# A change to a kernel

A Trainium2 kernel in raw Bass. Each change is traced through the code before it is run; then its result is given, and at the end why.

## The inputs

From the reference program:

~~~python
D_MODEL = 1024
BATCH = 1
SEQ = 512
DEPTH = 1
DEC_BATCH = 8
DEC_SEQ = 4
PAST_LEN = 4096
PAGE_SIZE = 128
MLSTM_WIDTH = D_MODEL // 2
MLSTM_HEADS = 4
MLSTM_DK = MLSTM_WIDTH // MLSTM_HEADS
MLSTM_DV = MLSTM_WIDTH // MLSTM_HEADS
CONV_WIDTH = D_MODEL - MLSTM_WIDTH
CONV_KERNEL = 31
CONV_GROUPS = 8
MIX_WIDTH = MLSTM_WIDTH + CONV_WIDTH
CHUNK = 64
IN_COLS = 4 * MLSTM_WIDTH + 2 * MLSTM_HEADS + 2 * CONV_WIDTH
PEER_HEADS = 8
N_KEYS = 128
N_EXPERTS = N_KEYS * N_KEYS
PEER_TOPK = 16
PEER_KEY_DIM = 256
PEER_HALF = PEER_KEY_DIM // 2
PEER_BLOCK = 256
EPS = 1e-6
kernel_name = 'hymba_mlstm_conformer_peer_step'
_drawn_inputs = setup_inputs
def setup_inputs(seed: int = 0) -> dict:
    key = jax.random.key(seed)
    ks = jax.random.split(key, 24)
    f32 = jnp.float32
    nrm = lambda k, s: jax.random.normal(k, s, dtype=f32)
    x_prompt = nrm(ks[0], (BATCH, SEQ, D_MODEL))
    x_sample = nrm(ks[1], (DEC_BATCH, DEC_SEQ, D_MODEL))
    state_C = 0.1 * nrm(ks[2], (DEPTH, DEC_BATCH, MLSTM_HEADS, MLSTM_DK, MLSTM_DV))
    state_n = 0.5 * nrm(ks[3], (DEPTH, DEC_BATCH, MLSTM_HEADS, MLSTM_DK))
    state_m = nrm(ks[4], (DEPTH, DEC_BATCH, MLSTM_HEADS))
    state_conv = 0.5 * nrm(ks[5], (DEPTH, DEC_BATCH, CONV_KERNEL - 1, CONV_WIDTH))
    norm_mix = 1.0 + 0.02 * nrm(ks[6], (DEPTH, D_MODEL))
    w_in = nrm(ks[7], (DEPTH, D_MODEL, IN_COLS)) * D_MODEL ** -0.5
    b_i = 0.1 * nrm(ks[8], (DEPTH, MLSTM_HEADS))
    b_f = 3.0 + 0.5 * nrm(ks[9], (DEPTH, MLSTM_HEADS))
    b_gates = jnp.concatenate([b_i, b_f], axis=-1)
    w_dw = nrm(ks[10], (DEPTH, CONV_KERNEL, CONV_WIDTH)) * CONV_KERNEL ** -0.5
    b_dw = 0.02 * nrm(ks[11], (DEPTH, CONV_WIDTH))
    gn_gain = 1.0 + 0.02 * nrm(ks[12], (DEPTH, CONV_WIDTH))
    gn_bias = 0.02 * nrm(ks[13], (DEPTH, CONV_WIDTH))
    w_out = nrm(ks[14], (DEPTH, MIX_WIDTH, D_MODEL)) * MIX_WIDTH ** -0.5
    norm_ffn = 1.0 + 0.02 * nrm(ks[15], (DEPTH, D_MODEL))
    w_query = nrm(ks[16], (DEPTH, D_MODEL, PEER_HEADS * PEER_KEY_DIM)) * D_MODEL ** -0.5
    keys1 = nrm(ks[17], (DEPTH, PEER_HEADS, N_KEYS, PEER_HALF)) * PEER_HALF ** -0.5
    keys2 = nrm(ks[18], (DEPTH, PEER_HEADS, N_KEYS, PEER_HALF)) * PEER_HALF ** -0.5
    u_experts = nrm(ks[19], (DEPTH, N_EXPERTS, D_MODEL)) * D_MODEL ** -0.5
    v_experts = 0.1 * nrm(ks[20], (DEPTH, N_EXPERTS, D_MODEL))
    norm_final = 1.0 + 0.02 * nrm(ks[21], (D_MODEL,))
    return {'x_prompt': x_prompt, 'x_sample': x_sample,
            'state_C': state_C, 'state_n': state_n, 'state_m': state_m, 'state_conv': state_conv,
            'norm_mix': norm_mix, 'w_in': w_in, 'b_gates': b_gates, 'w_dw': w_dw, 'b_dw': b_dw,
            'gn_gain': gn_gain, 'gn_bias': gn_bias, 'w_out': w_out, 'norm_ffn': norm_ffn,
            'w_query': w_query, 'keys1': keys1, 'keys2': keys2, 'u_experts': u_experts,
            'v_experts': v_experts, 'norm_final': norm_final}
def setup_inputs(seed=0):
    import zlib
    import numpy as np
    out = dict(_drawn_inputs(seed))
    spreads = {}
    factors = {'b_dw': 3.539, 'gn_gain': 5.921, 'gn_bias': 7.27, 'norm_ffn': 8.0, 'norm_final': 2.741}
    for name, (base, spread) in spreads.items():
        noise = np.random.default_rng([zlib.crc32(name.encode()), seed]).standard_normal(out[name].shape)
        drawn = base * np.exp(spread * noise) if base else spread * noise
        out[name] = __import__('jax').numpy.asarray(drawn.astype(out[name].dtype))
    for name, factor in factors.items():
        out[name] = (out[name] * factor).astype(out[name].dtype)
    return out
~~~

## The kernel

This version passes the check below. Parts that the changes do not touch are left out, as marked.

~~~python
import concourse.bass as bass
from concourse import mybir
from contextlib import ExitStack
D = 1024
KC = D // 128
SEQ, NB, NT = 512, 8, 4
NS = NB * NT
H = 4
CC = 4
TAPS = 31
HIST = TAPS - 1
QC = 16
PH = 8
TOPK = 16
PICKS = PH * TOPK
EPS = 1e-6
NEG = -1e30
LOW = -3e38
PAIRS = [(0, 1, 16, 0), (1, 1, 8, 16), (2, 1, 5, 24), (3, 1, 4, 29), (4, 1, 3, 33), (5, 3, 2, 36), (8, 8, 1, 42)]
CAND = 50
ROWS = [NS, 128, 128, 128, 128]
IN = [(1, 0), (2, 3, 4)]
OUT = [(1,), (2, 3, 4, 0)]
IN_COL = [128, 0, 0, 128, 256]
OUT_COL = [384, 0, 0, 128, 256]
INW = [128 + NS, 384]
OUTW = [128, 384 + NS]
PROMPT_W = [128, 384]
ACT_W = 384 + NS
XN_SLOT = [3, 0, 1, 2, 0]
V_ROW = [1, 0, 0, 1, 2]
AO = [1, 0, 2, 3, 4]
ORDER = [1, 2, 0, 3, 4]
EO = [ORDER.index(t) for t in range(5)]
N_IN, N_OUT = 24, 8
N_W = N_IN + N_OUT + QC
W_SLOTS = 4
KINDS_IN = [("g", c) if h == 0 else ("a", c) for c in range(CC) for h in range(2)] + \
           [(kind, c) for kind in "kqov" for c in range(H)]
CONV_RUNS = [((0,), (1,), (2, 3)), ((0, 1), (2, 3))]
PART = 32
N_PICK = [PICKS * NS // 128] + [PICKS] * 4
FIRST = [sum(N_PICK[s] for s in ORDER[:EO[t]]) for t in range(5)]
TOTAL = sum(N_PICK)
N_PART = TOTAL // PART
LEAD = 44
RING_U, RING_V = 6, 6
EARLY_V = 3
MORE_U, MORE_V = 5, 6
EARLY_UNTIL = FIRST[2]
WIDER_AT = FIRST[0] - PART
def plan_gathers():
    plan, u = [], 0
    for n in range(TOTAL):
        while u < min(TOTAL, n + LEAD):
            plan.append(("u", u))
            u += 1
        plan.append(("v", n))
    return plan
PLAN = plan_gathers()
U_BEFORE = [sum(kind == "u" for kind, _ in PLAN[:PLAN.index(("v", n))]) for n in range(TOTAL)]
def place_gathers():
    base = RING_U + RING_V
    rings = {"u": list(range(RING_U)), "v": list(range(RING_U, base + EARLY_V))}
    more = base + EARLY_V
    taken, turn = {}, {"u": 0, "v": 0}
    place = {}
# ... lines 68 to 76 left out
        slot = rings[kind][turn[kind] % len(rings[kind])]
        turn[kind] += 1
        times, before = taken.get(slot, (0, None))
# ... lines 80 to 82 left out
PLACE = place_gathers()
N_SLOTS = RING_U + RING_V + EARLY_V + MORE_U + MORE_V
EARLY_LAST = max(n for (kind, n), (slot, _, _) in PLACE.items()
                 if kind == "v" and RING_U + RING_V <= slot < RING_U + RING_V + EARLY_V)
GATES_AT = {min(TOTAL - 1, PART * p + 38): p for p in range(N_PART)}
FINAL_AT = {U_BEFORE[FIRST[t] + N_PICK[t] - 1] + 10: t for t in ORDER[:-1]}
def tile_of(n):
    return next(t for t in range(5) if FIRST[t] <= n < FIRST[t] + N_PICK[t])
# ... lines 91 to 113 left out
BANKS = order_of_banks()
NORMS = {"first": [(0, slice(0, CC))], "sample": [(1, slice(0, CC))], "rest": [(2 + c, slice(c, c + 1)) for c in range(CC)]}
FIRST_V = 15
V_IN = [0, 1, 1, 2, 3, 3, 4, 5, 6]
V_ATT = [(6, 7, 8), (9, 10, 11), (12, 13, 14)]
V_OUT = [15, 15, 16, 16, 17, 17, 18, 18]
V_QUERY = [20, 21, 22, 23, 24, 25, 26, 28]
GATES_IN = [0] * 15 + [1] * 8 + [2]
GATES_ATT = [2, 2, 3]
GATES_OUT = 3
U_CONV = [3, 2]
U_ATT = [(74, 77), (81, 85, 89), (93, 96, 100)]
U_OUT = [102, 105, 108, 111, 114, 117, 120, 124]
U_ROUTE2 = [(0, 0, 0), (3, 3, 3), (4, 4, 4), (4, 4, 4)]
U_ROUTE0 = (4, 4, 4)
U_LATE = 0
class Steps:
    def __init__(self, engine, sem):
        self.engine, self.sem, self.n = engine, sem, 0
    def __call__(self, ins):
        self.n += 1
        ins.then_inc(self.sem, 1)
    def done(self, but=0):
        if self.n - but > 0:
            self.engine.wait_ge(self.sem, self.n - but)
def build(nc, a, o):
    f32, u32 = mybir.dt.float32, mybir.dt.uint32
    ALU, ACT, AX = mybir.AluOpType, mybir.ActivationFunctionType, mybir.AxisListType
    J = BANKS
    with ExitStack() as ctx:
        def sb(name, shape, dt=f32):
            return ctx.enter_context(nc.sbuf_tensor(name, shape, dt))
        def sem(name):
            return ctx.enter_context(nc.semaphore(name))
        def view(region_, at, **dims):
            n = 1
            for d in dims.values():
                n *= d
            flat = region_[:, at:at + n]
            if len(dims) == 1:
                return flat
            names = " ".join(dims)
            return flat.rearrange(f"p ({names}) -> p {names}", **dims)
        x = sb("x_res", [128, 5, D])
        xn = sb("x_normed", [128, 4, D])
        w_ring = sb("w_ring", [128, W_SLOTS * D])
        W = view(w_ring, 0, s=W_SLOTS, k=KC, n=128)
# ... lines 161 to 172 left out
        sigo = [view(sigo_flat, 0, h=H, n=w) for w in INW]
        SCORE = 4 * H * INW[0]
        us = view(region, 4608, c=CC, b=NB, w=HIST + NT)
        qry = [view(sigo_flat, 640, s=2, n=OUTW[0]), view(sigo_flat, 0, s=2, n=OUTW[1])]
        keys_flat = sb("keys_T", [128, QC * 128])
        keys = view(keys_flat, 0, c=QC, k=128)
        ring = sb("ring", [128, (RING_U + RING_V) * D])
        homes = [(ring, s * D) for s in range(RING_U + RING_V)] + [(None, s) for s in (1, 2, 3)] + \
                [(w_ring, s * D) for s in range(4)] + [(actT_flat, s * D) for s in range(3)] + \
                [(keys_flat, 0), (keys_flat, D), (sigo_flat, 0), (up_flat, 0)]
        slot = [xn[:, at, :] if t is None else t[:, at:at + D] for t, at in homes]
        Cs = [view(ring, (RING_U + h) * D, b=NB, e=128) for h in range(H)]
        qm = [view(ring, (RING_U + 4) * D + h * 256, n=256) for h in range(H)]
        vm = [view(ring, (RING_U + 5) * D, b=NB, e=128), view(xn[:, 2, :], 0, b=NB, e=128)]
        Cp = sb("C_prompt", [128, H, 128])
        gain = sb("gain", [128, D])
        rowsIF = sb("rows_if", [4, 2, 384])
        scratch = sb("scratch", [128, 2432])
        att = view(scratch, 0, h=H, n=128)
        num = view(scratch, 512, h=H, e=128)
        kw = view(scratch, 1024, h=H, e=128)
        R = view(scratch, 1536, k=7, n=128)[0:4]
        lf = scratch[0:4, 1536:1536 + 384]
# ... lines 196 to 251 left out
        ss = sb("sum_squares", [128, 3, 5])
        rstd = sb("rstd", [128, 3, 5])
        pp = [ctx.enter_context(nc.psum_tensor(f"pp{i}", [128, 512], f32)) for i in range(2)]
        pa = ctx.enter_context(nc.psum_tensor("pa", [128, 2048], f32))
        yps = ctx.enter_context(nc.psum_tensor("y", [128, D], f32))
        pM = pA = pa[:, 0:512]
        pK = pC = pa[:, 512:1024]
        pB, pS = pa[:, 1024:1536], pa[:, 1536:2048]
        y2 = pa[:, 0:1024]
        Y = [yps, yps, y2, y2, yps]
        DEC, DA, DB, DN = 16, 48, 52, 84
        ld_x = [sem(f"ld_x{t}") for t in range(5)]
        ld_gmix, ld_gates, ld_conv, ld_hist = sem("ld_gmix"), sem("ld_gates"), sem("ld_conv"), sem("ld_hist")
        ld_keys, ld_state, ld_gain, ld_gain_y = sem("ld_keys"), sem("ld_state"), sem("ld_gain"), sem("ld_gain_y")
        ld_gffn, gffn_turned, gffn_ready = sem("ld_gffn"), sem("gffn_turned"), sem("gffn_ready")
        w_land = [sem(f"w_land{s}") for s in range(W_SLOTS)]
# ... lines 268 to 276 left out
        att_b, att_a, att_c, att_done = sem("att_b"), sem("att_a"), sem("att_c"), sem("att_done")
        vm_ready, cs_new, cs_added = sem("vm_ready"), sem("cs_new"), sem("cs_added")
        hs_ready, den_read = sem("hs_ready"), sem("den_read")
        x_sums, sumsq2, rstd2, xn_ready = sem("x_sums"), sem("sumsq2"), sem("rstd2"), sem("xn_ready")
        spread_x = sem("spread_x")
        scores_read, picked, picked_v = sem("scores_read"), sem("picked"), sem("picked_v")
        land = [sem(f"land{s}") for s in range(N_SLOTS)]
        u_free, v_done = sem("u_free"), sem("v_done")
        z_act, z_ready = sem("z_act"), sem("z_ready")
        sumsq3, y_ready = sem("sumsq3"), sem("y_ready")
        out_s, out_p, out_y = sem("out_s"), sem("out_p"), sem("out_y")
        s_act, s_dve, s_pool = sem("s_act"), sem("s_dve"), sem("s_pool")
        N_CONST, C_IDENT = 21, 2
        def filled(eng, job):
            eng.wait_ge(pp_full, J[job] + 1)
        def evacuated(eng, job):
            eng.wait_ge(pp_free[J[job] % 2], J[job] // 2 + 1)
        def bank(job):
            return pp[J[job] % 2]
        def free(job):
            return pp_free[J[job] % 2]
        def weight_job(n):
            g, i = divmod(n, N_W)
            if i < N_IN:
                return "in", g, i
            return ("out", g, i - N_IN) if i < N_IN + N_OUT else ("query", g, i - N_IN - N_OUT)
        def group_of(t):
            return 0 if t < 2 else 1
        def score_of(t, c):
            if t == 0:
                return v_flat[:, c * 128:(c + 1) * 128]
            at = (SCORE if t == 1 else (t - 2) * QC * 128) + c * 128
            return region[:, at:at + 128]
        def parts_before(t):
            return FIRST[t] // PART
        def cols_of(t):
            return slice(IN_COL[t], IN_COL[t] + ROWS[t])
        def out_cols_of(t):
            return slice(OUT_COL[t], OUT_COL[t] + ROWS[t])
        def norm_cols(unit):
            return {"first": slice(0, 128), "sample": slice(128, 128 + NS), "rest": slice(0, 384)}[unit]
        block = ctx.enter_context(nc.Block())
        @block.sync
        def _(sp):
            def load_x(t):
                src = a["x_sample"] if t == 0 else a["x_prompt"][(t - 1) * 128:t * 128, :]
                sp.dma_start(x[0:ROWS[t], t, :], src).then_inc(ld_x[t], 16)
            def load_w(lo, hi):
                for n in range(lo, hi):
                    if n >= W_SLOTS:
                        sp.wait_ge(pp_full, J[weight_job(n - W_SLOTS)] + 1)
                    sp.dma_start(W[:, n % W_SLOTS, :, :], a["w_all"][n % N_W]).then_inc(w_land[n % W_SLOTS], 16)
            load_x(1)
            load_x(0)
            sp.dma_start(gmix[:, :], a["gain_mix"]).then_inc(ld_gmix, 16)
            load_w(0, 4)
            sp.wait_ge(consts, C_IDENT)
            for at in range(2):
# ... lines 335 to 337 left out
            for dst, name in ((wdw[:, :, :], "w_dw"), (bdw[:, :], "b_dw"), (gng[:, :], "gn_gain"),
                              (gnb[:, :], "gn_bias"), (m0[:, :], "state_m"), (nsm[:, :, :], "state_n")):
                sp.dma_start(dst, a[name]).then_inc(ld_conv, 16)
            sp.dma_start(gffn_rows, a["norm_ffn"].rearrange("o (k p) -> (o k) p", p=128)).then_inc(ld_gffn, 16)
            load_w(4, 8)
            sp.dma_start(us[:, :, :, 0:HIST], a["conv_hist"]).then_inc(ld_hist, 16)
            load_w(8, 14)
            for h in range(H):
                sp.dma_start(Cs[h], a["state_C"][:, h, :, :]).then_inc(ld_state, 16)
            load_w(14, 18)
            sp.wait_ge(us_ready, len(CONV_RUNS[0]))
            sp.wait_ge(ld_hist, 16)
            sp.dma_start(o["conv_s"], us[:, :, :, NT:NT + HIST]).then_inc(out_s, 16)
            sp.dma_start(gain[:, :], a["norm_ffn"].broadcast_to([128, D])).then_inc(ld_gain, 16)
            load_w(18, 24)
            sp.dma_start(keys_flat[:, :], a["keys_T"].rearrange("p c k -> p (c k)")).then_inc(ld_keys, 16)
            load_w(24, 32)
            load_x(2)
            load_x(3)
            load_x(4)
            load_w(32, N_W + 8)
            for h in range(H):
                sp.wait_ge(cs_added, h + 1)
                sp.dma_start(o["C_s"][:, h, :, :], Cs[h]).then_inc(out_s, 16)
            sp.dma_start(o["n_s"], nsm[:, :, :]).then_inc(out_s, 16)
            sp.dma_start(o["m_s"], m0[:, :]).then_inc(out_s, 16)
            load_w(N_W + 8, N_W + N_IN)
            load_w(N_W + N_IN, N_W + N_IN + 4)
            sp.wait_ge(u_ready, 5)
            sp.dma_start(o["conv_p"], up[:, :, 384:384 + HIST]).then_inc(out_p, 16)
            load_w(N_W + N_IN + 4, N_W + N_IN + N_OUT + 4)
            sp.wait_ge(att_done, 5)
            sp.dma_start(o["C_p"], Cp[:, :, :]).then_inc(out_p, 16)
            sp.dma_start(o["n_p"], npr[:, :]).then_inc(out_p, 16)
            sp.dma_start(o["m_p"], mprev[:, :]).then_inc(out_p, 16)
            sp.wait_ge(xn_ready, 3)
            for s in range(1, 4):
                sp.dma_start(xn[NS * s:NS * (s + 1), XN_SLOT[0], :], xn[0:NS, XN_SLOT[0], :]).then_inc(spread_x, 16)
            load_w(N_W + N_IN + N_OUT + 4, 2 * N_W)
            sp.wait_ge(xn_ready, 5)
            sp.dma_start(gain[:, :], a["norm_final"].broadcast_to([128, D])).then_inc(ld_gain_y, 16)
            for t in ORDER:
                sp.wait_ge(y_ready, EO[t] + 1)
                if t == 0:
                    sp.dma_start(o["y_s"], x[0:NS, 0, :]).then_inc(out_y, 16)
                    continue
                rows = o["y_p"][(t - 1) * 128:t * 128, :].rearrange("(q c) d -> c q d", c=4)
                for c in range(4):
                    sp.dma_start(rows[c], x[32 * c:32 * c + 32, t, :]).then_inc(out_y, 16)
            sp.wait_ge(out_y, 16 * (4 * 4 + 1))
            sp.wait_ge(out_s, 16 * 7)
            sp.wait_ge(out_p, 16 * 4)
        @block.gpsimd
        def _(pool):
            step = Steps(pool, s_pool)
            n_const = [0]
            def const(ins):
                n_const[0] += 1
                ins.then_inc(consts, 1)
# ... lines 397 to 451 left out
            for j in range(TAPS):
                tap = view(zcols[:, j % 2, :], 0, c=CC, b=NB, t=NT)
                w = wdw[:, :, j].unsqueeze(2).unsqueeze(3).broadcast_to(shape)
                step(pool.tensor_tensor(tap, us[:, :, :, j:j + NT], w, ALU.mult))
                step.done()
                so_far = out if j else bdw[:, :].unsqueeze(2).unsqueeze(3).broadcast_to(shape)
                step(pool.tensor_tensor(out, tap, so_far, ALU.add))
            step.done()
# ... lines 460 to 462 left out
            for kind, n in PLAN:
                s, times, before = PLACE[kind, n]
                t = tile_of(n)
                if kind == "u" and n % PART == 0:
                    parts += 1
                    pool.wait_ge(picked, parts)
                if kind == "v" and n % PART == 0 and t:
                    parts_v += 1
                    pool.wait_ge(picked_v, parts_v)
                if (kind, n) == ("v", 0):
                    pool.wait_ge(out_s, 16 * 7)
                    pool.wait_ge(sumsq1, 3)
                if (kind, n) == ("u", WIDER_AT):
                    filled(pool, ("score", 1, QC - 1))
                    pool.wait_ge(out_p, 16 * 4)
                if before and before[0] == "u":
                    pool.wait_ge(u_free, before[1] + 1)
                elif before:
                    pool.wait_ge(v_done, before[1] // 4 * 4 + 4)
                at = n % (8 * PART)
                rows = idx
                if kind == "v" and t:
                    rows = idxT
                    at = n
                pool.indirect_dma_start(
                    out=slot[s], out_offset=None, in_=a["u_experts"] if kind == "u" else a["v_experts"],
                    in_offset=bass.IndirectOffsetOnAxis(ap=rows[:, at:at + 1], axis=0)
                ).then_inc(land[s], 16)
        @block.tensor
        def _(pe):
            def job(name):
                n = J[name]
                if n >= 2:
                    pe.wait_ge(pp_free[n % 2], n // 2)
                return pp[n % 2]
            def transposes(name, rows, block_of, count):
                p = job(name)
                for i in range(count):
                    ins = pe.transpose(p[:, i * 128:i * 128 + rows], block_of(i), ident[0:rows, 0:rows])
                ins.then_inc(pp_full, 1)
            def weights(n):
                pe.wait_ge(w_land[n % W_SLOTS], 16 * (n // W_SLOTS + 1))
                return W[:, n % W_SLOTS, :, :]
            def by_columns(name, n, width):
                w = weights(n)
                p = job(name)
                for k in range(KC):
                    ins = pe.matmul(p[:, 0:width], w[:, k, :], actT[:, k, 0:width], start=(k == 0), stop=(k == KC - 1))
                ins.then_inc(pp_full, 1)
            def by_rows(name, n, tiles, cols):
                w = weights(n)
                p = job(name)
                for i, t in enumerate(tiles):
                    for k in range(KC):
                        ins = pe.matmul(p[0:ROWS[t], i * 128:(i + 1) * 128], actT[:, k, cols(t)], w[:, k, :],
                                        start=(k == 0), stop=(k == KC - 1))
                ins.then_inc(pp_full, 1)
# ... lines 520 to 539 left out
            def project_in(g, i):
                n = g * N_W + i
                if KINDS_IN[i][0] == "v":
                    by_rows(("in", g, i), n, IN[g], cols_of)
                else:
                    by_columns(("in", g, i), n, INW[g])
# ... lines 546 to 559 left out
            def variances(unit):
                g = 1 if unit == "rest" else 0
                for i, (count, chunks) in enumerate(NORMS[unit]):
                    pe.wait_ge(squared, count + 1)
                    p = job(("var", unit, i))
                    p = p[:, :].rearrange("p (c n) -> p c n", c=chunks.stop - chunks.start)
                    cols = norm_cols(unit)
                    n = cols.stop - cols.start
                    for c in range(chunks.start, chunks.stop):
                        ins = pe.matmul(p[:, c - chunks.start, 0:n], halves[:, :], ct[g][:, c, cols], start=True, stop=True)
                    ins.then_inc(pp_full, 1)
# ... lines 571 to 586 left out
            def from_sample_state(heads):
                if heads[0] == 0:
                    pe.wait_ge(ld_state, 16 * H)
                for h in heads:
                    for b in range(NB):
# ... lines 592 to 599 left out
            def from_state(t):
                for h in range(H):
                    pe.matmul(pB[:, h * 128:(h + 1) * 128], qT[1][:, h, cols_of(t)], Cp[:, h, :], start=True, stop=True)
                pe.wait_ge(att_e, AO[t] + 1)
                for h in range(H):
                    ins = pe.matmul(pS[:, DB + h:DB + h + 1], qT[1][:, h, cols_of(t)], npr[:, h:h + 1], start=True, stop=True)
                ins.then_inc(att_b, 1)
            def keys_by_rows(t):
                g = group_of(t)
                p = job(("kTr", t))
                for h in range(H):
                    ins = pe.transpose(p[0:ROWS[t], h * 128:(h + 1) * 128], kT[g][:, h, cols_of(t)], ident[:, :])
                ins.then_inc(pp_full, 1)
# ... lines 613 to 632 left out
            def heads_back(t):
                rows = ROWS[t]
                pe.wait_ge(hs_ready, AO[t] + 1)
                transposes(("hT", t), rows, lambda h: num[0:rows, h, :], H)
            def output(g, j):
                if j == 0:
                    pe.wait_ge(mix_c, CC if g == 0 else 3 * CC)
                    pe.wait_ge(att_done, AO[OUT[g][-2 if g else 0]] + 1)
                by_rows(("out", g, j), g * N_W + N_IN + j, OUT[g], out_cols_of)
            def sample_state(h):
# ... lines 643 to 645 left out
                if h >= 2:
                    pe.wait_ge(cs_added, h - 1)
                out = y2 if h % 2 else yps
                for half in range(2):
# ... lines 650 to 678 left out
            def query_head(g, head):
                for c in (2 * head, 2 * head + 1):
                    by_columns(("query", g, c), g * N_W + N_IN + N_OUT + c, OUTW[g])
                for c in (2 * head, 2 * head + 1):
                    p = job(("score", g, c))
                    evacuated(pe, ("query", g, c))
                    for i, t in enumerate(OUT[g]):
                        rows = ROWS[t]
                        low = c // 4 * NS if t == 0 else 0
                        ins = pe.matmul(p[low:low + rows, i * 128:(i + 1) * 128], qry[g][:, c % 2, out_cols_of(t)],
                                        keys[:, c, :], start=True, stop=True)
                    ins.then_inc(pp_full, 1)
            done = [0]
            def experts(upto):
                for n in range(4 * done[0], 4 * upto, 4):
# ... lines 694 to 696 left out
                    if n == FIRST[t]:
                        if t == 1:
                            pe.wait_ge(cs_added, H)
                        elif t == 2:
                            pe.wait_ge(att_done, 5)
                        else:
                            pe.wait_ge(y_ready, EO[t] - 1)
                        for half in range(2):
                            pe.matmul(yt[0:rows, half * 512:(half + 1) * 512], (perm if t else ident)[0:rows, 0:rows],
                                      x[0:rows, t, half * 512:(half + 1) * 512], start=True, stop=True, skip_group_check=True)
                    if at == 0:
                        pe.wait_ge(z_ready, part + 1)
                    for i in range(n, n + 4):
                        s, times, _ = PLACE["v", i]
# ... lines 711 to 793 left out
        def _(act):
            step = Steps(act, s_act)
            A = act.activation
            def norm1(t):
                rows = ROWS[t]
                act.wait_ge(x_sums, AO[t] + 1)
                A(ss[0:rows, 0, t:t + 1], ss[0:rows, 0, t:t + 1], ACT.Sqrt, bias=eps[0:rows, :], scale=1.0 / D).then_inc(sumsq1, 1)
            def norm1_rest():
                for t in IN[1]:
                    act.wait_ge(ld_x[t], 16)
                    step.done()
                    step(A(xn[:, 1, :], x[:, t, :], ACT.Square, accum_out=ss[:, 0, t:t + 1]))
                step.done()
                A(ss[:, 0, 2:5], ss[:, 0, 2:5], ACT.Sqrt, bias=eps[:, :], scale=1.0 / D).then_inc(sumsq1, 1)
            def spread_T(name, t, half, col, gains):
                rows = ROWS[t]
                job = (name, t, half)
                filled(act, job)
                for i in range(4):
                    k = 4 * half + i
                    ins = A(actT[:, k, col:col + rows], bank(job)[:, i * 128:i * 128 + rows], ACT.Copy, scale=gains[:, k:k + 1])
                ins.then_inc(free(job), 1)
            def inputs(g):
                n = INW[g]
                for t in IN[g]:
                    for half in range(2):
                        spread_T("xT", t, half, IN_COL[t], gmix)
                job = ("gates", g)
                if g == 0:
                    act.wait_ge(ld_gates, 16 * 4)
                filled(act, job)
                step(A(rowsIF[:, 0, 0:n], bank(job)[0:H, 0:n], ACT.Identity, bias=bi[:, :]))
                A(rowsIF[:, 1, 0:n], bank(job)[32:32 + H, 0:n], ACT.Identity, bias=bf[:, :]).then_inc(free(job), 1)
            def log_rows(g):
                n = INW[g]
                act.wait_ge(neg_f, g + 1)
                step(A(lf[:, 0:n], lf[:, 0:n], ACT.Exp))
                step.done()
                A(lf[:, 0:n], lf[:, 0:n], ACT.Ln, bias=1.0).then_inc(log_f, 1)
            def input_chunk(g, i):
                n = INW[g]
                kind, c = KINDS_IN[i]
                if g and i == 0:
                    act.wait_ge(out_s, 16)
                    act.wait_ge(conv_s_done, 1)
                if g and i == 1:
# ... lines 840 to 867 left out
            def exp_rows(t):
                rows = ROWS[t]
                nb = NB if t == 0 else 1
                act.wait_ge(rows_set, AO[t] + 1)
                step(A(R[:, 3:6, 0:rows], R[:, 3:6, 0:rows], ACT.Exp))
                A(decR[:, 0:nb], decR[:, 0:nb], ACT.Exp).then_inc(rows_exp, 1)
            def exp_scores(t):
                rows = ROWS[t]
                act.wait_ge(att_e, AO[t] + 1)
                for h in range(H):
                    ins = A(att[0:rows, h, 0:rows], att[0:rows, h, 0:rows], ACT.Exp, bias=cols[0:rows, 0, h:h + 1])
                ins.then_inc(att_w, 1)
            def squares(unit):
                g = 1 if unit == "rest" else 0
                for count, chunks in NORMS[unit]:
                    act.wait_ge(centred, count + 1)
                    A(ct[g][:, chunks, norm_cols(unit)], cv[g][:, chunks, norm_cols(unit)], ACT.Square).then_inc(squared, 1)
            def deviations(unit):
                g = 1 if unit == "rest" else 0
                cols_ = norm_cols(unit)
                n = cols_.stop - cols_.start
                for i, (_, chunks) in enumerate(NORMS[unit]):
                    job = ("var", unit, i)
                    filled(act, job)
                    p = bank(job)[:, :].rearrange("p (c n) -> p c n", c=chunks.stop - chunks.start)
                    A(ct[g][:, chunks, cols_], p[:, :, 0:n], ACT.Sqrt, bias=eps[:, :]).then_inc(free(job), 1)
            def silus(unit):
                g = 1 if unit == "rest" else 0
                cols_ = norm_cols(unit)
                at = OUT_COL[0] if unit == "sample" else 0
                n = cols_.stop - cols_.start
                for count, chunks in NORMS[unit]:
                    act.wait_ge(normed, count + 1)
                    for c in range(chunks.start, chunks.stop):
                        A(actT[:, CC + c, at:at + n], cv[g][:, c, cols_], ACT.Silu, bias=gnb[:, c:c + 1],
                          scale=gng[:, c:c + 1]).then_inc(mix_c, 1)
            def sums_sqrt(lo, hi, rows):
                step.done()
                A(ss[0:rows, 1, lo:hi], ss[0:rows, 1, lo:hi], ACT.Sqrt, bias=eps[0:rows, :], scale=1.0 / D).then_inc(sumsq2, 1)
            def square2(t):
                rows = ROWS[t]
                step(A(region[0:rows, (t - 1) * D if t else 0:t * D if t else D], x[0:rows, t, :], ACT.Square,
                       accum_out=ss[0:rows, 1, t:t + 1]))
# ... lines 911 to 931 left out
            def gates(upto):
                for p in range(parts[0], upto):
                    act.wait_ge(u_free, PART * p + 24)
                    for h in range(2):
                        s = sub[:, p, TOPK * h:TOPK * (h + 1)]
                        step(A(s, s, ACT.Exp, accum_out=zsum[:, 2 * p + h:2 * p + h + 1]))
                    act.wait_ge(u_free, PART * (p + 1))
                    step.done()
                    A(dots[:, p % 4, :], dots[:, p % 4, :], ACT.Gelu).then_inc(z_act, 1)
# ... lines 941 to 944 left out
            def final(t):
                rows = ROWS[t]
                act.wait_ge(v_done, FIRST[t] + N_PICK[t])
                step(A(x[0:rows, t, :], Y[t][0:rows, :], ACT.Square, accum_out=ss[0:rows, 2, t:t + 1]))
                step.done()
                A(ss[0:rows, 2, t:t + 1], ss[0:rows, 2, t:t + 1], ACT.Sqrt, bias=eps[0:rows, :], scale=1.0 / D).then_inc(sumsq3, 1)
# ... lines 951 to 1025 left out
        def _(dve):
            step = Steps(dve, s_dve)
            def bc(ap, axis, shape):
                return ap.unsqueeze(axis).broadcast_to(shape)
            def gates(p):
# ... lines 1031 to 1044 left out
                if t == 0:
                    shape = [128, PART, NS]
                    dve.tensor_tensor(spots, bc(z[:, :], 2, shape), bc(fold[:, :], 1, shape), ALU.mult).then_inc(z_ready, 1)
                    return
                if p >= 2 and tile_of(PART * (p - 2)) == 0:
                    step(dve.memset(zcols[:, p % 2, :], 0.0))
                    step.done()
# ... lines 1052 to 1057 left out
            def final(t):
                rows = ROWS[t]
                dve.wait_ge(sumsq3, EO[t] + 1)
                if EO[t] == 0:
                    dve.wait_ge(ld_gain_y, 16)
                step(dve.reciprocal(rstd[0:rows, 2, t:t + 1], ss[0:rows, 2, t:t + 1]))
                step.done()
                dve.scalar_tensor_tensor(out=x[0:rows, t, :], in0=Y[t][0:rows, :], scalar=rstd[0:rows, 2, t:t + 1],
                                         in1=gain[0:rows, :], op0=ALU.mult, op1=ALU.mult).then_inc(y_ready, 1)
            done = [0]
            def dot_products(upto):
                for n in range(done[0], upto):
                    t = tile_of(n)
                    if n == FIRST[0]:
                        dve.wait_ge(spread_x, 48)
                    if n == FIRST[t]:
                        dve.wait_ge(xn_ready, EO[t] + 1)
                    s, times, _ = PLACE["u", n]
                    part, at = divmod(n, PART)
                    dve.wait_ge(land[s], 16 * (times + 1))
                    dve.scalar_tensor_tensor(out=slot[s], in0=slot[s], scalar=1.0, in1=xn[:, XN_SLOT[t], :],
                                             op0=ALU.mult, op1=ALU.mult,
                                             accum_out=dots[:, part % 4, at:at + 1]).then_inc(u_free, 1)
                    if n in GATES_AT:
                        gates(GATES_AT[n])
                    if n in FINAL_AT:
                        final(FINAL_AT[n])
                done[0] = max(done[0], upto)
            def conv(g, chunks):
                n = PROMPT_W[g]
                for j in range(TAPS):
                    for c in chunks:
# ... lines 1090 to 1093 left out
                        else:
                            step.done(but=len(chunks) - 1)
                            step(dve.scalar_tensor_tensor(out=out, in0=win, scalar=wdw[:, c, j:j + 1], in1=out,
                                                          op0=ALU.mult, op1=ALU.add))
                    if g and j % 4 == 3:
                        dot_products(done[0] + U_CONV[chunks[0] // 2])
                if chunks[-1] == CC - 1:
                    step.done()
                    dve.nop(nofuse=True).then_inc(conv_done, 1)
            def sum_of_squares(row, t, junk):
                rows = ROWS[t]
                dve.scalar_tensor_tensor(out=junk, in0=x[0:rows, t, :], scalar=1.0, in1=x[0:rows, t, :], op0=ALU.mult, op1=ALU.mult,
                                         accum_out=ss[0:rows, row, t:t + 1]).then_inc(x_sums, 1)
            def root1(t, i):
                rows = ROWS[t]
                step(dve.reciprocal(rstd[0:rows, 0, t:t + 1], ss[0:rows, 0, t:t + 1]))
                step.done()
                dve.tensor_scalar(diag[0:rows, i, 0:rows], ident[0:rows, 0:rows], rstd[0:rows, 0, t:t + 1], None,
                                  ALU.mult).then_inc(diag_ready, 1)
            def gate_rows(g):
                n = INW[g]
                evacuated(dve, ("gates", g))
                dve.scalar_tensor_tensor(out=lf[:, 0:n], in0=rowsIF[:, 1, 0:n], scalar=-1.0, in1=rowsIF[:, 1, 0:n],
                                         op0=ALU.mult, op1=ALU.min).then_inc(neg_f, 1)
                dve.wait_ge(log_f, g + 1)
                step(dve.scalar_tensor_tensor(out=rowsIF[:, 1, 0:n], in0=rowsIF[:, 1, 0:n], scalar=0.0, in1=lf[:, 0:n],
                                              op0=ALU.min, op1=ALU.subtract))
                step.done()
                rows_of(IN[g][0])
# ... lines 1123 to 1143 left out
            def centre(unit):
                g = 1 if unit == "rest" else 0
                cols_ = norm_cols(unit)
                n = cols_.stop - cols_.start
                for i, (_, chunks) in enumerate(NORMS[unit]):
                    job = ("mean", unit, i)
                    filled(dve, job)
                    p = bank(job)[:, :].rearrange("p (c n) -> p c n", c=chunks.stop - chunks.start)
                    step(dve.tensor_tensor(cv[g][:, chunks, cols_], cv[g][:, chunks, cols_], p[:, :, 0:n], ALU.subtract))
                    step.done()
                    dve.nop(nofuse=True).then_inc(centred, 1)
                    dve.nop(nofuse=True).then_inc(free(job), 1)
            def scale(unit):
                g = 1 if unit == "rest" else 0
                cols_ = norm_cols(unit)
                for i, (_, chunks) in enumerate(NORMS[unit]):
                    evacuated(dve, ("var", unit, i))
                    step(dve.reciprocal(ct[g][:, chunks, cols_], ct[g][:, chunks, cols_]))
                    step.done()
                    dve.tensor_tensor(cv[g][:, chunks, cols_], cv[g][:, chunks, cols_], ct[g][:, chunks, cols_],
                                      ALU.mult).then_inc(normed, 1)
# ... lines 1165 to 1203 left out
            def exponents(t):
                rows = ROWS[t]
                nb = NB if t == 0 else 1
                dve.wait_ge(att_in, AO[t] + 1)
                step(dve.tensor_copy(cols[0:rows, :, :], pS[0:rows, 0:16].rearrange("p (k h) -> p k h", h=H)))
                step(dve.tensor_copy((decS if t == 0 else dec)[:, :], pS[:, DEC:DEC + H * nb]))
                step.done()
                neg = negS if t == 0 else negP
                dve.tensor_tensor(att[0:rows, :, 0:rows], bc(neg[:, :], 1, [rows, H, rows]),
                                  pM.rearrange("p (h n) -> p h n", h=H)[0:rows, :, 0:rows], ALU.subtract).then_inc(att_e, 1)
            def keys_weighted(t):
                rows = ROWS[t]
                job = ("kTr", t)
                filled(dve, job)
                dve.tensor_tensor(kw[0:rows, :, :], bank(job)[0:rows, :].rearrange("p (h e) -> p h e", h=H),
                                  bc(cols[0:rows, 3, :], 2, [rows, H, 128]), ALU.mult).then_inc(free(job), 1)
            def weighted(t):
                rows = ROWS[t]
                dve.wait_ge(att_w, AO[t] + 1)
                dve.tensor_tensor(att[0:rows, :, 0:rows], att[0:rows, :, 0:rows],
                                  pK.rearrange("p (h n) -> p h n", h=H)[0:rows, :, 0:rows], ALU.mult).then_inc(att_p, 1)
# ... lines 1225 to 1281 left out
            def masked(h):
                if h >= 2:
                    dve.wait_ge(cs_new, h - 1)
                dve.tensor_tensor(vm[h % 2][0:NS], bc(v[0:NS, 1, h, :], 1, [NS, NB, 128]),
                                  bc(bmask[:, :], 2, [NS, NB, 128]), ALU.mult).then_inc(vm_ready, 1)
            def sample_state(h):
# ... lines 1288 to 1296 left out
                step.done()
                dve.tensor_tensor(Cs[h].rearrange("p b e -> p (b e)"),
                                  Cs[h].rearrange("p b e -> p (b e)"), (y2 if h % 2 else yps)[:, :],
                                  ALU.add).then_inc(cs_added, 1)
            def residual(g, j):
                job = ("out", g, j)
                filled(dve, job)
                span = slice(j * 128, (j + 1) * 128)
                if g:
                    step(dve.tensor_tensor(x[:, 2:5, span], x[:, 2:5, span],
                                           bank(job)[:, 0:384].rearrange("p (t e) -> p t e", t=3), ALU.add))
                    ins = dve.tensor_tensor(x[0:NS, 0, span], x[0:NS, 0, span], bank(job)[0:NS, 384:512], ALU.add)
                else:
                    ins = dve.tensor_tensor(x[:, 1, span], x[:, 1, span], bank(job)[:, 0:128], ALU.add)
                ins.then_inc(free(job), 1)
            def norm2(t):
                rows = ROWS[t]
                if EO[t] == 0:
                    dve.wait_ge(ld_gain, 16)
                if t in (2, 3):
                    dve.wait_ge(v_done, EARLY_LAST // 4 * 4 + 4)
                dve.scalar_tensor_tensor(out=xn[0:rows, XN_SLOT[t], :], in0=x[0:rows, t, :], scalar=rstd[0:rows, 1, t:t + 1],
                                         in1=gain[0:rows, :], op0=ALU.mult, op1=ALU.mult).then_inc(xn_ready, 1)
            def top_lists(t, part):
                g = group_of(t)
                s = [score_of(t, 4 * part + i) for i in range(4)]
                last = 4 * part + 3 if t else QC - 1
                evacuated(dve, ("score", g, last))
                evacuated(dve, ("score", g, last - 1))
                topu = topi.bitcast(u32)
                for half in range(2):
                    k = slice(8 * half, 8 * half + 8)
                    for c in range(4):
                        step(dve.max(topv[:, c, k], s[c]))
                    step.done()
                    for c in range(4):
                        step(dve.max_index(topu[:, c, k], topv[:, c, k], s[c]))
                    if half == 0:
                        step.done()
                        for c in range(4):
                            step(dve.match_replace(s[c], topv[:, c, k], s[c], LOW))
                        step.done()
                step.done()
                dve.tensor_copy(topf[:, :, :], topu[:, :, :]).then_inc(scores_read, 1)
                dve.wait_ge(scores_read, parts_before(t) + part + 1)
            def candidates(t, part):
                step(dve.tensor_single_scalar(both[:, 2:4, 0, :], both[:, 2:4, 0, :], 128.0, ALU.mult))
                step.done()
# ... lines 1345 to 1373 left out
                step.done()
            def experts_of(t, part):
                shape = [128, TOPK, CAND]
                for h in range(2):
# ... lines 1378 to 1388 left out
                if t:
                    dve.transpose(idxT[:, mine], idx[:, now]).then_inc(picked_v, 1)
            def routing(t, part, ahead=(0, 0, 0)):
                top_lists(t, part)
                dot_products(done[0] + ahead[0])
                candidates(t, part)
                dot_products(done[0] + ahead[1])
                experts_of(t, part)
                dot_products(done[0] + ahead[2])
# ... lines 1398 to 1424 left out
            dve.wait_ge(sumsq2, 1)
            dve.reciprocal(rstd[:, 1, 1:2], ss[:, 1, 1:2]).then_inc(rstd2, 1)
            dve.wait_ge(rstd2, 1)
            norm2(1)
# ... lines 1429 to 1482 left out
            dve.wait_ge(sumsq2, 2)
            step(dve.reciprocal(rstd[0:NS, 1, 0:1], ss[0:NS, 1, 0:1]))
            step.done()
            dve.tensor_scalar(diag[0:NS, 0, 0:NS], ident[0:NS, 0:NS], rstd[0:NS, 1, 0:1], None, ALU.mult).then_inc(diag_ready, 1)
            dve.wait_ge(sumsq2, 3)
            dve.reciprocal(rstd[:, 1, 2:5], ss[:, 1, 2:5]).then_inc(rstd2, 1)
            dve.wait_ge(rstd2, 2)
            dot_products(FIRST[2])
            norm2(2)
            norm2(0)
            for part, ahead in enumerate(U_ROUTE2):
                routing(2, part, ahead)
            norm2(3)
            norm2(4)
            routing(0, 0, U_ROUTE0)
            for t in (3, 4):
                for part in range(4):
                    dot_products(FIRST[t] - 64 + 32 * part + (0 if t == 3 else U_LATE))
                    routing(t, part, (4, 4, 4))
            dot_products(TOTAL)
            final(ORDER[-1])
def kernel(x_prompt, x_sample, state_C, state_n, state_m, state_conv, norm_mix, w_in, b_gates, w_dw, b_dw,
           gn_gain, gn_bias, w_out, norm_ffn, w_query, keys1, keys2, u_experts, v_experts, norm_final):
    import numpy as np
    import concourse.bacc as bacc
    from concourse.bass_utils import run_bass_kernel_spmd
    def chunks(w):
        k, n = w.shape
        return w.reshape(k // 128, 128, n // 128, 128).transpose(2, 1, 0, 3)
    w = H * 128
    wi = w_in[0]
    part = {"q": wi[:, 0:w], "k": wi[:, w:2 * w], "v": wi[:, 2 * w:3 * w], "o": wi[:, 3 * w:4 * w],
            "a": wi[:, 4 * w + 2 * H:4 * w + 2 * H + w], "g": wi[:, 4 * w + 2 * H + w:]}
    part = {name: chunks(p) for name, p in part.items()}
    w_all = np.concatenate([np.stack([part[kind][c] for kind, c in KINDS_IN]), chunks(w_out[0]), chunks(w_query[0])])
    chan = lambda p: p.reshape(CC, 128).T
    ins = {
# ... lines 1520 to 1537 left out
    a = {name: nc.dram_tensor(f"in_{name}", p.shape, mybir.dt.from_np(p.dtype), kind="ExternalInput").ap()
         for name, p in ins.items()}
    o = {name: nc.dram_tensor(f"out_{name}", shape, mybir.dt.float32, kind="ExternalOutput").ap()
# ... lines 1541 to 1554 left out
~~~

## The check

Each version is built for the chip and then run in the instruction-level simulator with its race detector on. The run must end, and the outputs must be finite and agree with the reference within bounds. A version can fail by a data race, a semaphore race, a deadlock, NaN or inf, wrong values, a read of memory that it has not written, or a refusal by the build. The simulator fills memory that was never written with NaN and refuses most reads of bytes that still belong to an earlier tile.

## Change 1, to the kernel above

~~~diff
--- before.py
+++ after.py
@@ -27,11 +27,12 @@
 OUTW = [128, 384 + NS]
 PROMPT_W = [128, 384]
 ACT_W = 384 + NS
-XN_SLOT = [3, 0, 1, 2, 0]
+XN_SLOT = {1: 0, 0: 3}
 V_ROW = [1, 0, 0, 1, 2]
 AO = [1, 0, 2, 3, 4]
 ORDER = [1, 2, 0, 3, 4]
 EO = [ORDER.index(t) for t in range(5)]
+XN_ORDER = [1, 0, 2, 3, 4]
 N_IN, N_OUT = 24, 8
 N_W = N_IN + N_OUT + QC
 W_SLOTS = 4
@@ -44,8 +45,8 @@
 TOTAL = sum(N_PICK)
 N_PART = TOTAL // PART
 LEAD = 44
-RING_U, RING_V = 6, 6
-EARLY_V = 3
+RING_U, RING_V = 6, 8
+EARLY_V = 1
 MORE_U, MORE_V = 5, 6
 EARLY_UNTIL = FIRST[2]
 WIDER_AT = FIRST[0] - PART
@@ -176,8 +177,8 @@
         qry = [view(sigo_flat, 640, s=2, n=OUTW[0]), view(sigo_flat, 0, s=2, n=OUTW[1])]
         keys_flat = sb("keys_T", [128, QC * 128])
         keys = view(keys_flat, 0, c=QC, k=128)
-        ring = sb("ring", [128, (RING_U + RING_V) * D])
-        homes = [(ring, s * D) for s in range(RING_U + RING_V)] + [(None, s) for s in (1, 2, 3)] + \
+        ring = sb("ring", [128, 12 * D])
+        homes = [(ring, s * D) for s in range(12)] + [(None, s) for s in (1, 2, 3)] + \
                 [(w_ring, s * D) for s in range(4)] + [(actT_flat, s * D) for s in range(3)] + \
                 [(keys_flat, 0), (keys_flat, D), (sigo_flat, 0), (up_flat, 0)]
         slot = [xn[:, at, :] if t is None else t[:, at:at + D] for t, at in homes]
@@ -186,6 +187,7 @@
         vm = [view(ring, (RING_U + 5) * D, b=NB, e=128), view(xn[:, 2, :], 0, b=NB, e=128)]
         Cp = sb("C_prompt", [128, H, 128])
         gain = sb("gain", [128, D])
+        gain_y = xn[:, XN_SLOT[1], :]
         rowsIF = sb("rows_if", [4, 2, 384])
         scratch = sb("scratch", [128, 2432])
         att = view(scratch, 0, h=H, n=128)
@@ -258,6 +260,7 @@
         pK = pC = pa[:, 512:1024]
         pB, pS = pa[:, 1024:1536], pa[:, 1536:2048]
         y2 = pa[:, 0:1024]
+        xn_now = pa[:, 1024:2048]
         Y = [yps, yps, y2, y2, yps]
         DEC, DA, DB, DN = 16, 48, 52, 84
         ld_x = [sem(f"ld_x{t}") for t in range(5)]
@@ -284,7 +287,7 @@
         u_free, v_done = sem("u_free"), sem("v_done")
         z_act, z_ready = sem("z_act"), sem("z_ready")
         sumsq3, y_ready = sem("sumsq3"), sem("y_ready")
-        out_s, out_p, out_y = sem("out_s"), sem("out_p"), sem("out_y")
+        out_s, out_c, out_p, out_y = sem("out_s"), sem("out_c"), sem("out_p"), sem("out_y")
         s_act, s_dve, s_pool = sem("s_act"), sem("s_dve"), sem("s_pool")
         N_CONST, C_IDENT = 21, 2
         def filled(eng, job):
@@ -341,28 +344,24 @@
             sp.dma_start(gffn_rows, a["norm_ffn"].rearrange("o (k p) -> (o k) p", p=128)).then_inc(ld_gffn, 16)
             load_w(4, 8)
             sp.dma_start(us[:, :, :, 0:HIST], a["conv_hist"]).then_inc(ld_hist, 16)
-            load_w(8, 14)
-            for h in range(H):
-                sp.dma_start(Cs[h], a["state_C"][:, h, :, :]).then_inc(ld_state, 16)
-            load_w(14, 18)
+            load_w(8, 18)
             sp.wait_ge(us_ready, len(CONV_RUNS[0]))
             sp.wait_ge(ld_hist, 16)
             sp.dma_start(o["conv_s"], us[:, :, :, NT:NT + HIST]).then_inc(out_s, 16)
             sp.dma_start(gain[:, :], a["norm_ffn"].broadcast_to([128, D])).then_inc(ld_gain, 16)
-            load_w(18, 24)
+            load_w(18, 30)
             sp.dma_start(keys_flat[:, :], a["keys_T"].rearrange("p c k -> p (c k)")).then_inc(ld_keys, 16)
-            load_w(24, 32)
+            load_w(30, 36)
+            for h in range(H):
+                sp.dma_start(Cs[h], a["state_C"][:, h, :, :]).then_inc(ld_state, 16)
+            load_w(36, 38)
             load_x(2)
             load_x(3)
             load_x(4)
-            load_w(32, N_W + 8)
-            for h in range(H):
-                sp.wait_ge(cs_added, h + 1)
-                sp.dma_start(o["C_s"][:, h, :, :], Cs[h]).then_inc(out_s, 16)
+            load_w(38, N_W + N_IN + 4)
+            sp.wait_ge(cs_added, 1)
             sp.dma_start(o["n_s"], nsm[:, :, :]).then_inc(out_s, 16)
             sp.dma_start(o["m_s"], m0[:, :]).then_inc(out_s, 16)
-            load_w(N_W + 8, N_W + N_IN)
-            load_w(N_W + N_IN, N_W + N_IN + 4)
             sp.wait_ge(u_ready, 5)
             sp.dma_start(o["conv_p"], up[:, :, 384:384 + HIST]).then_inc(out_p, 16)
             load_w(N_W + N_IN + 4, N_W + N_IN + N_OUT + 4)
@@ -370,12 +369,12 @@
             sp.dma_start(o["C_p"], Cp[:, :, :]).then_inc(out_p, 16)
             sp.dma_start(o["n_p"], npr[:, :]).then_inc(out_p, 16)
             sp.dma_start(o["m_p"], mprev[:, :]).then_inc(out_p, 16)
-            sp.wait_ge(xn_ready, 3)
+            sp.wait_ge(xn_ready, XN_ORDER.index(0) + 1)
             for s in range(1, 4):
                 sp.dma_start(xn[NS * s:NS * (s + 1), XN_SLOT[0], :], xn[0:NS, XN_SLOT[0], :]).then_inc(spread_x, 16)
             load_w(N_W + N_IN + N_OUT + 4, 2 * N_W)
-            sp.wait_ge(xn_ready, 5)
-            sp.dma_start(gain[:, :], a["norm_final"].broadcast_to([128, D])).then_inc(ld_gain_y, 16)
+            sp.wait_ge(u_free, FIRST[2])
+            sp.dma_start(gain_y, a["norm_final"].broadcast_to([128, D])).then_inc(ld_gain_y, 16)
             for t in ORDER:
                 sp.wait_ge(y_ready, EO[t] + 1)
                 if t == 0:
@@ -385,7 +384,8 @@
                 for c in range(4):
                     sp.dma_start(rows[c], x[32 * c:32 * c + 32, t, :]).then_inc(out_y, 16)
             sp.wait_ge(out_y, 16 * (4 * 4 + 1))
-            sp.wait_ge(out_s, 16 * 7)
+            sp.wait_ge(out_s, 16 * 3)
+            sp.wait_ge(out_c, 16 * H)
             sp.wait_ge(out_p, 16 * 4)
         @block.gpsimd
         def _(pool):
@@ -470,7 +470,10 @@
                     parts_v += 1
                     pool.wait_ge(picked_v, parts_v)
                 if (kind, n) == ("v", 0):
-                    pool.wait_ge(out_s, 16 * 7)
+                    for h in range(H):
+                        pool.wait_ge(cs_added, h + 1)
+                        pool.dma_start(o["C_s"][:, h, :, :], Cs[h]).then_inc(out_c, 16)
+                    pool.wait_ge(out_c, 16 * H)
                     pool.wait_ge(sumsq1, 3)
                 if (kind, n) == ("u", WIDER_AT):
                     filled(pool, ("score", 1, QC - 1))
@@ -1063,19 +1066,24 @@
                 step(dve.reciprocal(rstd[0:rows, 2, t:t + 1], ss[0:rows, 2, t:t + 1]))
                 step.done()
                 dve.scalar_tensor_tensor(out=x[0:rows, t, :], in0=Y[t][0:rows, :], scalar=rstd[0:rows, 2, t:t + 1],
-                                         in1=gain[0:rows, :], op0=ALU.mult, op1=ALU.mult).then_inc(y_ready, 1)
+                                         in1=gain_y[0:rows, :], op0=ALU.mult, op1=ALU.mult).then_inc(y_ready, 1)
             done = [0]
+            def rows_normed(t):
+                return xn[0:ROWS[t], XN_SLOT[t], :] if t in XN_SLOT else xn_now
             def dot_products(upto):
                 for n in range(done[0], upto):
                     t = tile_of(n)
                     if n == FIRST[0]:
                         dve.wait_ge(spread_x, 48)
                     if n == FIRST[t]:
-                        dve.wait_ge(xn_ready, EO[t] + 1)
+                        if EO[t] and t:
+                            dve.wait_ge(u_free, n)
+                            norm2(t)
+                        dve.wait_ge(xn_ready, XN_ORDER.index(t) + 1)
                     s, times, _ = PLACE["u", n]
                     part, at = divmod(n, PART)
                     dve.wait_ge(land[s], 16 * (times + 1))
-                    dve.scalar_tensor_tensor(out=slot[s], in0=slot[s], scalar=1.0, in1=xn[:, XN_SLOT[t], :],
+                    dve.scalar_tensor_tensor(out=slot[s], in0=slot[s], scalar=1.0, in1=xn[:, XN_SLOT[t], :] if t in XN_SLOT else xn_now,
                                              op0=ALU.mult, op1=ALU.mult,
                                              accum_out=dots[:, part % 4, at:at + 1]).then_inc(u_free, 1)
                     if n in GATES_AT:
@@ -1313,9 +1321,9 @@
                 rows = ROWS[t]
                 if EO[t] == 0:
                     dve.wait_ge(ld_gain, 16)
-                if t in (2, 3):
+                if t == 0:
                     dve.wait_ge(v_done, EARLY_LAST // 4 * 4 + 4)
-                dve.scalar_tensor_tensor(out=xn[0:rows, XN_SLOT[t], :], in0=x[0:rows, t, :], scalar=rstd[0:rows, 1, t:t + 1],
+                dve.scalar_tensor_tensor(out=rows_normed(t), in0=x[0:rows, t, :], scalar=rstd[0:rows, 1, t:t + 1],
                                          in1=gain[0:rows, :], op0=ALU.mult, op1=ALU.mult).then_inc(xn_ready, 1)
             def top_lists(t, part):
                 g = group_of(t)
@@ -1488,12 +1496,9 @@
             dve.reciprocal(rstd[:, 1, 2:5], ss[:, 1, 2:5]).then_inc(rstd2, 1)
             dve.wait_ge(rstd2, 2)
             dot_products(FIRST[2])
-            norm2(2)
             norm2(0)
             for part, ahead in enumerate(U_ROUTE2):
                 routing(2, part, ahead)
-            norm2(3)
-            norm2(4)
             routing(0, 0, U_ROUTE0)
             for t in (3, 4):
                 for part in range(4):
~~~

### Trace

1. Inventory.
- Constants: `XN_SLOT` shrinks to tiles 1 and 0, `XN_ORDER` is new, `RING_V` goes 6→8 and `EARLY_V` 3→1.
- Buffers: `ring` stays 12·D and `homes` keeps its entries. `gain_y` names `xn[:, 0]`. `xn_now` is `pa[:, 1024:2048]`, the two banks of `pB` and `pS`.
- Semaphore: `out_c` is new.
- SP: the `Cs` load moves behind `load_w(30, 36)`, keys behind `load_w(18, 30)`, x tiles 2 to 4 behind `load_w(36, 38)`. `C_s` stores leave SP. n_s/m_s stores move behind `load_w(38, N_W + N_IN + 4)`. The spread wait becomes 2. `gain_y` loads after `u_free` 128. Final waits change.
- Pool: stores `C_s` before v0.
- DVE: `final` reads `gain_y`; `norm2` of tiles 2, 3 and 4 moves into `dot_products`; the `v_done` wait moves to tile 0.

2. Numbers. `N_PICK` is 32 for tile 0 and 128 otherwise. With `ORDER` 1,2,0,3,4, `FIRST` is 0, 128, 256, 288, 416 in that order, and TOTAL is 544. `WIDER_AT` is 224.

3. Slot table. `homes` has 12+3+4+3+4 = 26 entries; `N_SLOTS` is 6+8+1+5+6 = 26. `more` is 15 in both versions. Slots 12 and 13 are `xn[1]` and `xn[2]`, now ordinary v slots; slot 14 is `xn[3]`, early. Tile 1 keeps `xn[0]`, which is in no ring. Nothing after the change norms into `xn[1]` or `xn[2]`, so those slots may serve v to the end.

4. First writes to slots 12 and 13. `norm1_rest` writes `xn[:, 1, :]`, and `vm[1]` is `xn[:, 2, :]`. Before v0 Pool waits `sumsq1` 3 and, in the loop, `cs_added` 4. The first covers ACT's junk, the second covers the last head's `vm` as PE input. Closed.

5. Does `norm2(0)` wait for something DVE itself must still produce? It waits `v_done >= EARLY_LAST // 4 * 4 + 4` after 128 dot products. Gates have then run at n=38, 70 and 102, releasing parts 0 to 2, that is v0 to v95. The early list has 9 slots (6..14) before and after; slot 14 takes v8, v17, ..., v80 if the switch happens at u128, which the plan issues just before v85. That gives 84, below 96. The switching lines of `place_gathers` are left out. The old `norm2(2)` waited at the same point over the wider set 12..14, whose last member is at least as late, so the new wait is not stricter.

6. Ring-length changes. After the switch, with 8 slots, v89 takes slot 6, last held by v81 (wait 84); v92 takes slot 9, held by v84 (wait 88, and v87 is issued). In steady state v n waits at most n. At widening, v187 takes slot 10, last used by v173 (wait 176, issued). No trip waits on its own group.

7. Count of `xn_ready`. Increments run `norm2(1)`, `norm2(0)`, then 2, 3, 4. At n=0, `EO[1]` is 0, so no norm, wait 1. At n=128: wait `u_free` 128, `norm2(2)`, wait 3; `norm2(0)` already stands before the routing loop. At n=256: t is 0, no norm, wait 2 plus `spread_x` 48. At n=288 and 416: norms, waits 4 and 5. The SP spread waits `XN_ORDER.index(0) + 1` = 2, which is exactly the tile 0 write. These match.

8. Is `xn_now` overwritten while still being read? `dve.wait_ge(u_free, n)` requires all n previous dot products, including the last reader of the old rows. The read after write is guarded by the `xn_ready` wait on the following line. The Trainium skill's Vector page warns that the pipeline drain alone does not make a read after write safe; here semaphores do it both ways.

9. Operand legality. `norm2` writes fp32 to PSUM from two SBUF inputs. The dot product has `slot[s]` in SBUF and only `xn_now` in PSUM. The Trainium skill's PSUM page allows VectorE one PSUM tensor input and 4-byte writes; both hold. `final` reads `Y` in PSUM and `gain_y` in SBUF, also one.

10. Who else touches the last two banks of `pa`? `pB`/`pS` serve attention. The first `norm2(2)` comes after `sumsq2` 3, which needs the group 1 residuals, and `output(1, 0)` waits `att_done` 5. Expert sums use `yps` and `pa[:, 0:1024]`, so PE's `y2` writes during tile 2 fall in other banks. No printed later user of columns 1024 to 2047 exists. Parts of `experts` and `gates` are left out.

11. `gain_y`. Its DMA overwrites `xn[0]` after `u_free` 128, when all tile 1 dots are done. The first reader, `final(1)`, stands at n = 171+10 = 181 and waits `ld_gain_y` 16. SP reaches the load after the query weights of group 1, which routing of tile 2 needs anyway. `gain` keeps `norm_ffn`, so the late `norm2(3)` and `norm2(4)` read the right gain. Values of `x[:, 3]` and `x[:, 4]` are still residuals then, since `final` of a tile follows its dots.

12. `C_s` stores. Pool waits `cs_added` h+1 before each store, then `out_c` 64 before v0 overwrites slots 6 to 13. `out_c` has only these four increments, and SP ends on 16·H. `out_s` now gets conv_s, n_s and m_s: 48, matching. ACT's `out_s` 16 wait at g=1, i=0 precedes input chunks whose completion SP needs (weight 71's job) before it issues n_s; no mixed increments.

13. Is n_s stored too early with only `cs_added` 1? SP has first passed `load_w(.., 76)`, whose last load waits for weight job 71, the input job i=23 of group 1. `V_IN` begins at i=15 with 0, then 1, so PE seems to have passed `wait_ge(cs_added, H)` before that job. The call site is left out, yet even the printed order leaves this well after sample state.

14. Later `Cs` load: deadlock? `load_w(30, 36)` waits through weight job 31, the last output of group 0. PE's `ld_state` 64 wait sits in `from_sample_state`. `output(0, 0)` needs only `att_done` 1, tile 1, since `OUT[0]` is `(1,)` and tile 0 is in `OUT[1]`. Sample attention therefore need not precede group 0 outputs, though its place in PE's program is left out. Likewise x tiles 2 to 4 now wait for query job 33; `norm1_rest` is ACT's reader and its call site is left out. No printed line makes a cycle.

15. Keys: issued after the load of weight 29, before weights 32 and up, so the first score job finds them on the way. No cycle.

16. Weighing. No printed line yields a race, wrong value or refusal. The riskiest new access is the in-place rewrite of `xn_now` for tiles 3 and 4, closed by `dve.wait_ge(u_free, n)` before `norm2(t)`. The residual risk is a deadlock from the moved `Cs` or x loads against unseen call sites. The forecast is a pass.

Verdict before the run: it passes the check (chance of passing: 77 in 100).

### Result

The version passed the check. It also gave the right result on a Trainium2 chip.

## Why change 1 passed

A near version deadlocked:

~~~text
DeadlockException: Deadlock detected!
simulate(): machine quiescent with 17 timeline(s) still parked — deadlock:
  core 0 I-10670: parked on SemWait { wait: SyncWait { sync_type: semaphore, id: 123, ant_name: Some("pp_free1"), wait_mode: sem_ge_imm, wait_value: Some(78), wait_reg: None }, receive_overhead_ns: 11 }
  core 0 I-1385: parked on SemWait { wait: SyncWait { sync_type: semaphore, id: 186, ant_name: Some("u_free"), wait_mode: sem_ge_imm, wait_value: Some(129), wait_reg: None }, receive_overhead_ns: 8 }
[cut]
~~~

From that version to this one:

~~~diff
--- before.py
+++ after.py
@@ -33,4 +33,5 @@
 ORDER = [1, 2, 0, 3, 4]
 EO = [ORDER.index(t) for t in range(5)]
+XN_ORDER = [1, 0, 2, 3, 4]
 N_IN, N_OUT = 24, 8
 N_W = N_IN + N_OUT + QC
@@ -369,5 +370,5 @@
             sp.dma_start(o["n_p"], npr[:, :]).then_inc(out_p, 16)
             sp.dma_start(o["m_p"], mprev[:, :]).then_inc(out_p, 16)
-            sp.wait_ge(xn_ready, 3)
+            sp.wait_ge(xn_ready, XN_ORDER.index(0) + 1)
             for s in range(1, 4):
                 sp.dma_start(xn[NS * s:NS * (s + 1), XN_SLOT[0], :], xn[0:NS, XN_SLOT[0], :]).then_inc(spread_x, 16)
@@ -1079,5 +1080,5 @@
                             dve.wait_ge(u_free, n)
                             norm2(t)
-                        dve.wait_ge(xn_ready, EO[t] + 1)
+                        dve.wait_ge(xn_ready, XN_ORDER.index(t) + 1)
                     s, times, _ = PLACE["u", n]
                     part, at = divmod(n, PART)
@@ -1496,8 +1497,7 @@
             dve.wait_ge(rstd2, 2)
             dot_products(FIRST[2])
+            norm2(0)
             for part, ahead in enumerate(U_ROUTE2):
                 routing(2, part, ahead)
-                if part == 1:
-                    norm2(0)
             routing(0, 0, U_ROUTE0)
             for t in (3, 4):
~~~

The easiest break is SP's order. `sp.wait_ge(xn_ready, XN_ORDER.index(0) + 1)` stands before `load_w(N_W + N_IN + N_OUT + 4, 2 * N_W)`, which brings group 1's query weights from c = 4 on. `routing(2, 1, ...)` begins with `top_lists`, which waits for score c = 7.

In the passing version DVE runs `norm2(1)` and then `norm2(0)` before any routing of tile 2. `xn_ready` reaches 2, SP passes and the weights arrive. Of the gathers, `norm2(0)` itself needs only ones that stand in `PLAN` before u128, if `EARLY_LAST` is 80 (its placing lines are partly left out).

The near version waited `xn_ready` 3. Its third increment, `norm2(0)`, stood after routing part 1, and the second, `norm2(2)`, comes at dot product 128, after part 1's `top_lists`. That routing needed weights SP had not loaded: a cycle SP, PE, ACT, DVE.

The message fits. The wait for `u_free` 129 is likely Pool wanting dot product 128's slot. The wait for `pp_free1` 78 is likely DVE's `evacuated` for a score. The message names neither engine and is cut.

Moving `norm2(0)` alone, with SP still waiting 3, would leave the cycle (not run). The rule comes from the code: each engine issues in order, so a wait must not need work placed behind its dependant.

The trace in hindsight. The forecast was right. Step 7 decided it in part: it counted the SP wait of 2 against the order of `norm2` calls, and step 5 showed that the early `norm2(0)` can be met. Step 7 did not follow SP on to the query weights from c = 4, nor to `top_lists`, which is the real hazard. Step 16 called the `xn_now` rewrite riskiest instead. Steps 5 and 6 rest on left-out lines of `place_gathers`, step 10 on those of `experts` and `gates`, and steps 13 and 14 on unprinted call sites. The pass, in the simulator and on the chip, settles the deadlock doubts of step 14 and the outcome of step 13.

To carry over. When producers that share a counting semaphore are reordered, recount each waiter's threshold, then check what the waiting queue issues next (here weight loads) and whether the remaining producers need it.
